# A change to a kernel

A Trainium2 kernel in Tile. Each change is traced through the code before it is run; then its result is given, and at the end why.

## The inputs

From the reference program:

~~~python
D_MODEL = 1024
BATCH = 1
SEQ = 256
DEPTH = 1
MEM_LEN = 256
NSA_HEADS = 8
NSA_GROUPS = 2
NSA_HPG = NSA_HEADS // NSA_GROUPS
NSA_DH = D_MODEL // 16
NSA_WIDTH = NSA_HEADS * NSA_DH
KV_WIDTH = NSA_GROUPS * NSA_DH
CMP_LEN = 32
CMP_STRIDE = 16
SEL_BLOCK = 64
SEL_TOP = 16
WINDOW = 512
NSA_QBLOCK = 64
CONV_WIDTH = D_MODEL // 2
CONV_K = 31
GLA_HEADS = 4
GLA_DK = D_MODEL // 16
GLA_DV = D_MODEL // 8
GLA_RANK = 16
GLA_TAU = 16.0
GLA_CHUNK = 64
REL_BUCKETS = 32
REL_MAX_DIST = 128
XA_HEADS = 4
XA_DH = D_MODEL // XA_HEADS
N_EXPERTS = 32
TOP_K = 4
D_EXPERT = D_MODEL
SWIGLU_ALPHA = 1.702
SWIGLU_LIMIT = 7.0
MOE_BLOCK = 128
N_BRANCH = 3
BRANCH_WIDTH = D_MODEL // 2
DEEPNORM_ALPHA = (2 * DEPTH) ** 0.25
DEEPNORM_BETA = (8 * DEPTH) ** -0.25
IN_SIZES = (NSA_WIDTH, 6 * KV_WIDTH, 3 * NSA_HEADS, 2 * CONV_WIDTH,
            GLA_HEADS * GLA_DK, GLA_HEADS * GLA_DK, GLA_HEADS * GLA_DV, GLA_RANK,
            GLA_HEADS * GLA_DV, N_BRANCH * D_MODEL)
~~~

The reference program's inputs, by name, type and shape:

~~~text
x: float32 [1, 256, 1024]
mem: float32 [1, 256, 1024]
rel_bias: float32 [32, 8]
w_in: float32 [1, 1024, 6952]
cmp_pe: float32 [1, 2, 32, 64]
cmp_w1: float32 [1, 2, 32, 64, 64]
cmp_b1: float32 [1, 2, 64]
cmp_w2: float32 [1, 2, 64, 64]
conv_w: float32 [1, 31, 512]
conv_b: float32 [1, 512]
conv_norm_g: float32 [1, 512]
conv_norm_b: float32 [1, 512]
gla_gate_w: float32 [1, 16, 256]
gla_gate_b: float32 [1, 256]
gla_norm_g: float32 [1, 128]
w_branch: float32 [1, 3, 512, 1024]
w_out: float32 [1, 1024, 1024]
xa_wq: float32 [1, 1024, 1024]
xa_wkv: float32 [1, 1024, 2048]
xa_wo: float32 [1, 1024, 1024]
router_w: float32 [1, 1024, 32]
router_b: float32 [1, 32]
expert_w_gu: float32 [1, 32, 1024, 2048]
expert_b_gu: float32 [1, 32, 2048]
expert_w_down: float32 [1, 32, 1024, 1024]
expert_b_down: float32 [1, 32, 1024]
norm_g: float32 [1, 3, 1024]
norm_b: float32 [1, 3, 1024]
~~~

## The kernel

This version passes the check below. Parts that the changes do not touch are left out, as marked.

~~~python
import math
from contextlib import ExitStack
import numpy as np
import concourse.bass as bass
import concourse.tile as tile
from concourse import mybir
import concourse._compat as _compat
def _warn_once_fixed(msg, *args, **kwargs):
    kwargs.pop("level", None)
_compat.warn_once_per_call_stack = _warn_once_fixed
_compat.log.warn_once_per_call_stack = _warn_once_fixed
try:
# ... lines 13 to 25 left out
P = 128
S = 256
D = 1024
E = 32
CAP = 64
# ... lines 31 to 44 left out
        self.tiles = tiles
# ... lines 46 to 49 left out
class Front:
    def __init__(self, tc, I):
        self.tc, self.nc, self.I = tc, tc.nc, I
        self.after, self.ahead, self.quick, self.pooled = [], [], 1, 0
# ... lines 54 to 72 left out
        at = 0
# ... lines 74 to 90 left out
        with self.tc.high_priority(offset=PRIO):
# ... lines 92 to 158 left out
    def consts(self, cst, keep):
        nc, I = self.nc, self.I
# ... lines 161 to 166 left out
        nc.gpsimd.affine_select(out=self.ident[:], in_=self.ones[:], pattern=[[-1, P]], compare_op=ALU.is_equal,
                                fill=0.0, base=0, channel_multiplier=1)
# ... lines 169 to 189 left out
    def rel_table(self, pool):
        nc, I = self.nc, self.I
# ... lines 192 to 197 left out
        nc.gpsimd.dma_start(oh, I['onehot'])
# ... lines 199 to 213 left out
        nc, I = self.nc, self.I
# ... lines 215 to 227 left out
    def conv_in(self, pool):
        nc, I = self.nc, self.I
# ... lines 230 to 234 left out
        for i in range(2):
            first = self.gate(sg[:, 2 * i:2 * i + 2, :], gb[i][:].rearrange("p (m t) -> p m t", m=2))
# ... lines 237 to 239 left out
        self.cu, self.first = u, first
    def conv_out(self, pool):
# ... lines 242 to 255 left out
        def end():
# ... lines 257 to 277 left out
            for m in range(4):
                nc.scalar.activation(y[:, m, :], y[:, m, :], AF.Identity, scale=cp[:, m, 32:33], bias=cp[:, m, 33:34])
# ... lines 280 to 288 left out
        nc, I = self.nc, self.I
# ... lines 290 to 309 left out
    def misc_in(self, keep, pool):
        nc, I = self.nc, self.I
# ... lines 312 to 318 left out
        with self.tc.issue_after(self.first.ins):
# ... lines 320 to 346 left out
        nc.scalar.activation(az[:], az[:], AF.Ln, bias=self.ones[:, 0:1])
# ... lines 348 to 353 left out
    def gla(self, pool, opool):
        nc, I = self.nc, self.I
        lm = pool.tile([P, 6, 64], I32, name="lm")
        nc.gpsimd.dma_start(lm[:], I['levels'])
        at = pool.tile([P, 2, 4, P], F32, name="gat")
# ... lines 359 to 365 left out
        for lev in range(-1, 8):
            if lev < 0:
                L = R = None
            else:
                hw = 1 << lev
                halves = lambda a: (lambda v: (v[:, :, 0, :], v[:, :, 1, :]))(
# ... lines 372 to 374 left out
                (bl, br), (dl, dr), (xl, xr) = halves(B), halves(dd[:]), halves(xx[:])
                ql, qr = halves(q)
                kl, kr = halves(k)
# ... lines 378 to 448 left out
        nc, I = self.nc, self.I
# ... lines 450 to 507 left out
    def nsa(self, pool, opool, wide):
# ... lines 509 to 512 left out
        def weights(t, br, g):
# ... lines 514 to 519 left out
            for i0 in range(0, 4, hb):
# ... lines 521 to 524 left out
                bias = wide[:, g * 4 + i0:g * 4 + i0 + hb, :]
                bias = bias[:, :, off:off + 225:16] if br == 0 else bias[:, :, off:off + nk]
                nc.vector.tensor_add(s[:, i0:i0 + hb, 0:nk],
                                     b[:].rearrange("p (i k) -> p i k", k=st)[:, 0:hb, 0:nk], bias)
# ... lines 529 to 533 left out
            for i in range(4):
                nc.scalar.activation(s[:, i, 0:nk], s[:, i, 0:nk], AF.Exp, bias=mx[:, i:i + 1], accum_out=cf[:, i:i + 1])
# ... lines 536 to 567 left out
        acc, before, pts = {}, [], []
# ... lines 569 to 584 left out
    def merge(self, pool, merged, br, o, first, last, mh, ml):
        nc, I = self.nc, self.I
        for half in range(2):
# ... lines 588 to 592 left out
            for i in range(2):
# ... lines 594 to 596 left out
                if first:
# ... lines 598 to 631 left out
    def mem_in(self, m):
        mem = self.ring.tile([P, 2, D], F32, name="w")
# ... lines 634 to 640 left out
    def queries(self, xo, q):
        for c in range(2):
            self.four(q[:, 4 * c:4 * c + 4, :], self.projT(self.I['xa_wq'], c * 512, xo), scale=1.0 / 16)
    def values(self, m, v, c):
        b = self.projN(self.I['xa_wkv'], D + c * 512, m)
        for t in range(2):
            self.copy(v[:, t, c * 512:c * 512 + 512], b[t][:])
    def weights(self, pool, q, kT, pr):
        nc = self.nc
        for t in range(2):
# ... lines 651 to 654 left out
            for h2 in range(2):
# ... lines 656 to 663 left out
                for hh in range(2):
                    h = h2 * 2 + hh
                    nc.scalar.activation(p[:, h, :], b[:, hh * S:hh * S + S], AF.Exp, bias=mx[:, h:h + 1],
# ... lines 667 to 684 left out
    def mixed(self, xo, v, pt):
        nc = self.nc
        oh, ol = xo
# ... lines 688 to 694 left out
class Moe:
    def __init__(self, f):
        self.f, self.nc, self.tc, self.I = f, f.nc, f.tc, f.I
    def prepare(self, cst, pool):
        nc, I, f = self.nc, self.I, self.f
# ... lines 700 to 719 left out
        nc.gpsimd.affine_select(out=tri[:], in_=ones[:], pattern=[[1, P]], compare_op=ALU.is_gt, fill=0.0, base=0,
# ... lines 721 to 726 left out
        nc.gpsimd.iota(self.io[:], pattern=[[1, P]], base=1, channel_multiplier=0, allow_small_or_imprecise_dtypes=True)
# ... lines 728 to 739 left out
    def route(self, cst, wk, w, o, into, enter, r, x2h, row):
# ... lines 741 to 761 left out
        def high(t, c):
            nc.scalar.activation(x2h[:, t, cols(c)], r[:, t, cols(c)], AF.Identity, scale=rs(t), bias=shift(t))
# ... lines 764 to 781 left out
        base = wk.tile([P, 2, E], F32, name="base")
        def moved(t):
            nc.vector.tensor_scalar_mul(base[:, t, :], self.rc[:, 0, :], shift(t))
            nc.vector.tensor_add(base[:, t, :], base[:, t, :], self.rc[:, 1, :])
        def largest(t):
            v = lg[:, t, 0:E]
            nc.vector.scalar_tensor_tensor(v, lb[t][:, 0:E], rs(t), base[:, t, :], op0=ALU.mult, op1=ALU.add)
# ... lines 789 to 797 left out
        def between(bank):
# ... lines 799 to 804 left out
        banks = f.out_proj(w, o, enter, {(0, 0): lambda b: rows(0, 0, b), (0, 1): first_rows, (1, 0): between}, into)
# ... lines 806 to 810 left out
        for c in range(2):
            high(1, c)
            nc.scalar.activation(r[:, 1, cols(c)], r[:, 1, cols(c)], AF.Identity, scale=rs(1), bias=shift(1))
# ... lines 814 to 823 left out
        for t in range(2):
            nc.scalar.activation(G[:, t, :], lg[:, t, 0:E], AF.Exp, bias=nm[:, t:t + 1])
# ... lines 826 to 845 left out
    def residual(self, gb, x2):
        nc, f = self.nc, self.f
        for i in range(2):
            dg = self.tile("xno", [P, D])
# ... lines 850 to 871 left out
    def load(self, e, last=False):
        W = {}
        for k in range(8):
            w = self.ring_of()
            self.nc.sync.dma_start(w[:].rearrange("p a b -> p (a b)"), self.I['expert_w_gu'][e, k * P:k * P + P, :])
            W[k] = w[:].rearrange("p a b -> p (a b)")
        for k in (0, 2, 1, 3):
# ... lines 879 to 881 left out
            for a, z in ((0, 1), (1, 2)) if last and k == 3 else ((0, 2),):
                self.nc.sync.dma_start(v[:, a * D:z * D].rearrange("p (j d) -> p j d", j=z - a), rows(a, z))
            for i in range(2):
                W[8 + 2 * k + i] = v[:, i * D:i * D + D]
        return W
    def biases(self, pool):
        nc, I = self.nc, self.I
        self.own = pool
        self.bt = self.tile("ye", [P, 2, 512])
# ... lines 891 to 893 left out
    def setup(self, cst):
        nc, f, t = self.nc, self.f, self.bt
        self.bd = self.tile("xno", [P, D])
# ... lines 897 to 905 left out
    def tile(self, name, shape, dt=F32, bufs=1):
        return (self.own if name == "ye" else self.wk).tile(shape, dt, name=name, bufs=bufs)
    def halves(self, name, n):
        v = self.tile(name, [P, 2, n], F32R)
        return [v[:, t, :] for t in range(2)]
    def onehot(self, pe, parts):
        for t in range(2):
            for e, base, n, c in parts:
                self.nc.vector.tensor_scalar(pe[t][:, c:c + n], self.io[:, 0:n], float(base), self.posm[:, t, e:e + 1],
                                             op0=ALU.add, op1=ALU.is_equal)
        return pe
    def take(self, pe, xn, c):
        b = self.pm.tile([P, 512], F32, name="m")
        n, s = pe[0].shape[1], slice(c * 512, c * 512 + 512)
        for i, (x, t) in enumerate(((self.x2h, 0), (self.x2l, 0), (self.x2h, 1), (self.x2l, 1))):
            self.nc.tensor.matmul(b[0:n, :], pe[t], x[:, t, s], start=(i == 0), stop=(i == 3))
        self.f.copy(xn[0:n, s], b[0:n, :])
    def turn(self, xn, xT, half):
        b = self.pm.tile([P, 512], F32, name="m")
        n = xT.shape[2]
        for i in range(4):
            d = half * 4 + i
            self.f.transpose(b[:, i * n:i * n + n], xn[0:n, d * P:d * P + P])
        for i in range(4):
            self.scaled(xT[:, half * 4 + i, :], b[:, i * n:i * n + n], half * 4 + i, half)
    def scaled(self, out, in_, d, on_dve):
# ... lines 932 to 934 left out
        else:
            self.nc.scalar.activation(out, in_, AF.Identity, scale=g, bias=t)
    def gather_T(self, pe, xT, xT1, j):
# ... lines 938 to 942 left out
        for v in range(2):
            d = 2 * j + v
            self.scaled(xT[:, d, :], b[:, v * S:v * S + P], d, v)
            self.scaled(xT1[:, d, :], b[:, v * S + P:v * S + S], d, v)
    def gather(self, pe, xn, xT):
        for c in range(2):
            self.take(pe, xn, c)
        for half in range(2):
            self.turn(xn, xT, half)
# ... lines 952 to 963 left out
    def gates_of(self, e, pe, w):
        return self.gates_T(self.gates(pe, [(e, 0, c, w) for c in range(0, P, w)], "xTo"), self.tile("pgTo", [P, 2, P]))
    def places(self, blocks):
        return [self.gu() if w == CAP else self.pm.tile([P, 512], F32, name="m") for _, w in blocks]
    def gu(self):
        return [self.pgu.tile([P, 512], F32, name=name) for name in "gu"]
    def up(self, e, W, blocks, gus, between=(), lag=0):
        nc = self.nc
        at = 4
# ... lines 973 to 975 left out
        if blocks[-1][1] != CAP:
# ... lines 977 to 979 left out
        def part(gu, xT, w, k):
            for c in range(4):
                h, j = c % 2, c // 2
                dst = gu[j][w * h:w * h + w, :] if w == CAP else gu[w * c:w * c + w, :]
                nc.tensor.matmul(dst, xT[:, k, :], W[k][:, c * 512:c * 512 + 512], start=(k == 0),
                                 stop=(k == 7 and at != 7), skip_group_check=True)
        def bias(gu, w):
            for j in range(2):
                if w == CAP:
                    nc.tensor.matmul(gu[j][:], pick, self.bg[:, j, :], start=False, stop=(at == 7), skip_group_check=True)
                else:
                    nc.tensor.matmul(gu[:], picks[:, P + 64 - 64 * j:2 * P + 64 - 64 * j], self.bg[:, j, :],
                                     start=False, stop=(at == 7 and j == 1), skip_group_check=True)
        for step in range(8 + lag):
            now = [(gu, xT, w, step - lag * i) for i, (gu, (xT, w)) in enumerate(zip(gus, blocks))]
            for gu, xT, w, k in now:
                if 0 <= k < 8:
                    part(gu, xT, w, k)
            for gu, xT, w, k in now:
                if k == at:
                    bias(gu, w)
            for when, fn in between:
# ... lines 1002 to 1004 left out
    def act(self, gu, w, uc):
        nc = self.nc
        n = 2 * w
        g, u = gu if w == CAP else (gu[0:64, :], gu[64:128, :])
        gc = self.tile("gc", [P, 512])
        sg = self.row(4)
        hs = [slice(0, 256), slice(256, 512)]
        def clip_g(s):
            nc.vector.tensor_scalar_min(gc[0:n, s], g[:, s], 7.0)
            nc.scalar.activation(sg[0:n, s], gc[0:n, s], AF.Sigmoid, scale=1.702)
        def clip_u(s):
            nc.vector.tensor_scalar(uc[0:n, s], u[:, s], 7.0, -7.0, op0=ALU.min, op1=ALU.max)
        def prod(s):
            nc.vector.tensor_mul(gc[0:n, s], gc[0:n, s], sg[0:n, s])
            nc.vector.scalar_tensor_tensor(uc[0:n, s], uc[0:n, s], 1.0, gc[0:n, s], op0=ALU.add, op1=ALU.mult)
        clip_g(hs[0])
        clip_u(hs[0])
        clip_g(hs[1])
        prod(hs[0])
        clip_u(hs[1])
        prod(hs[1])
        return uc
    def pick(self, e):
        pk = self.wk.tile([P, 64], F32, name="pk")
        self.nc.vector.tensor_scalar_mul(pk[:], self.half[:, 32:96], self.sel[:, e:e + 1])
        return pk
    def rows_up(self, W, xT, gu, pk, between=()):
        nc = self.nc
        for k in range(8):
            for c in range(4):
                nc.tensor.matmul(gu[32 * c:32 * c + 32, :], xT[:, k, :], W[k][:, c * 512:c * 512 + 512], start=(k == 0),
                                 stop=(k == 7), skip_group_check=True)
            if k == 4:
                for j in range(2):
                    nc.tensor.matmul(gu[64 * j:64 * j + 64, :], pk[:], self.bg[:, j, :].bitcast(F32), start=False, stop=False,
                                     skip_group_check=True)
            for when, fn in between:
                if when == k:
                    fn()
    def rows_down(self, W, uc, r, between=()):
        nc = self.nc
        hT = self.hT_of(uc, 32)
        pd = self.pm.tile([P, 512], F32, name="m")
        self.down(W, [(hT, 32, pd)], between)
        ye = self.ye[r:r + 32]
        for c in range(2):
            self.f.copy(ye[:, c, :], pd[64 * c + 32:64 * c + 64, :])
        for c in range(2):
            nc.vector.tensor_add(ye[:, c, :], ye[:, c, :], pd[64 * c:64 * c + 32, :])
    def hT_of(self, uc, w):
# ... lines 1055 to 1058 left out
        for i in range(2):
            for j in (2 * i, 2 * i + 1):
                f.transpose(b[:, j * n:j * n + n], uc[0:n, j * P:j * P + P])
            src = b[:, 2 * i * n:(2 * i + 2) * n].rearrange("p (j s) -> p j s", j=2)
            if i:
                nc.vector.tensor_copy(hT[:, 2 * i:2 * i + 2, 0:n], src)
            else:
                f.copy(hT[:, 2 * i:2 * i + 2, 0:n], src)
        return hT
    def down(self, W, blocks, between=()):
        ks = (0, 1, 4, 5, 2, 3, 6, 7)
        for i, k in enumerate(ks):
            h, j = k // 4, k % 4
            for hT, w, pd in blocks:
                for c in range(2):
                    p0 = 64 * c + (0 if w == CAP else 32 * (i % 2))
                    self.nc.tensor.matmul(pd[p0:p0 + w, :], hT[:, j, h * w:h * w + w], W[8 + k][:, c * 512:c * 512 + 512],
                                          start=(i < P // (2 * w)), stop=(i >= 8 - P // (2 * w)), skip_group_check=True)
            for at, fn in between:
                if at == i:
                    fn()
    def combine(self, pgT, ye, alone=False, last=False):
        for t in range(2):
            for c in range(2):
                rows, v = (slice(64 * c, 64 * c + 64), 0) if alone else (slice(0, P), c)
                self.nc.tensor.matmul(self.y[t][c][:], pgT[rows, t, :], ye[rows, v, :], start=False, stop=last,
                                      skip_group_check=True)
    def block_up(self, e, W, xT, w):
        blocks = [(xT, w)]
        gu = self.up(e, W, blocks, self.places(blocks))[0]
        return self.act(gu, w, self.tile("uc", [P, 512], bufs=2))
    def block_down(self, e, W, pe, uc, w, name="xno"):
        pgT = self.gates_of(e, pe, w)
        pd = self.pm.tile([P, 512], F32, name="m")
        self.down(W, [(self.hT_of(uc, w), w, pd)])
        ye = self.tile(name, [P, D])
        self.f.copy(ye[:, 0:512], pd[:])
        self.combine(pgT, ye[:].rearrange("p (c d) -> p c d", c=2), True)
    def run(self, out, split):
        nc, tc, f = self.nc, self.tc, self.f
        compute = [ENG.PE, ENG.Activation, ENG.DVE]
        order = [(i + FIRST) % E for i in range(E)]
        def slots_from(e):
            pe = self.halves("pe", P)
            parts = [(order[e + i], 0, CAP, i * CAP) for i in range(2)]
            gates = [(order[e + i], i * CAP, i * CAP, CAP) for i in range(2)]
            return self.onehot(pe, parts), gates
        def gates_all():
            b = self.pm.tile([P, 512], F32, name="m")
            for t in range(2):
                f.transpose(b[0:E, t * P:t * P + P], self.G[:, t, :])
            nc.vector.tensor_copy(GT, b[0:E, 0:S])
        def bias(t):
            for h in range(2):
                nc.tensor.matmul(self.y[t][h][:], GT[:, t * P:t * P + P], self.bd[0:E, h * 512:h * 512 + 512],
                                 start=False, stop=False, skip_group_check=True)
        def busy():
            b = self.pm.tile([P, 512], F32, name="m")
            for _ in range(8):
                nc.tensor.matmul(b[:], self.x2h[:, 0, 0:P], self.x2h[:, 0, 0:512], start=True, stop=True)
        GT = self.tile("pgTo", [P, 2, P])[0:E, 0:2, :].rearrange("e t p -> e (t p)")
        xT = self.wk.tile([P, 8, P], F32, name="xT0", tag="xn")
        xT1 = self.tile("xT", [P, 8, P])
        pe = [self.wk.tile([P, S], F32R, name="pe0", tag=tag, bufs=n)[:] for tag, n in (("pe", 1), ("pgT", 2))]
        zero = self.wk.tile([1, P], F32R, name="zero", tag="pg")
        nc.vector.tensor_scalar_mul(zero[:], self.io[0:1, :], 0.0)
        for t in range(2):
            nc.vector.tensor_tensor(out=pe[t].rearrange("p (e s) -> p e s", e=4), in0=self.io[:, None, 0:CAP].to_broadcast([P, 4, CAP]),
                                    in1=self.posm[:, t, FIRST:FIRST + 4, None].to_broadcast([P, 4, CAP]), op=ALU.is_equal)
        self.gate()
        self.cnt = self.mcst.tile([1, E + 1], I32, name="cnt")
        nc.vector.tensor_copy(self.cnt[:, 0:E], self.cf[:])
        nc.vector.tensor_reduce(self.cnt[:, E:E + 1], self.cf[:], axis=AX.X, op=ALU.max)
        xT2 = xT, xT1
        self.gather_T(pe, *xT2, 0)
        for t in range(2):
            for c in range(2):
                nc.tensor.matmul(self.y[t][c][:], zero[:], self.x2h[0:1, t, c * 512:c * 512 + 512], start=True, stop=False,
                                 skip_group_check=True)
        split()
        parts = [(order[e], e * CAP, e * CAP, CAP) for e in range(2)]
        pe0 = pe
        done, counts = None, {}
        def count(e):
# ... lines 1143 to 1150 stand in the diff
                gb, x2 = (self.ring_of(True)[:].rearrange("p a b -> p (a b)").rearrange("p (t d) -> p t d", t=2) for _ in range(2))
                self.residual(gb, x2)
            x = order[e]
            W = self.load(x, e == E - 1)
            first, end, lead = e == 0, e == E - 1, e % 2 == 0
            c = 0 if lead else CAP
            ahead = not lead and not end
            hooks, pk = [], self.pick(x)
            n = counts.pop(e)
            if lead:
                pg = self.gates(pe, parts)
                pgT = self.tile("pgT", [P, 2, P], bufs=2)
                hooks.append((5, lambda: self.gates_T(pg, pgT)))
            if ahead:
                pe1, parts1 = slots_from(e + 1)
                if e > 1:
                    xn1 = self.tile("xn", [P, D])
            if first:
                for j, at in ((1, 0), (2, 2), (3, 4)):
                    hooks.append((at, lambda j=j: self.gather_T(pe0, *xT2, j)))
                hooks.append((5, gates_all))
            if e in (MID + 2, MID + 4):
                self.add(x2, (e - MID) // 2 - 1)
                if e == MID + 2:
                    for i, name in enumerate(('norm_g', 'norm_b')):
                        nc.gpsimd.dma_start(x2[i:i + 1, 0, :], self.I[name][2:3, :])
            if e == MID + 6:
                self.last_rows(gb, x2[0:2, 0, :])
# ... lines 1179 to 1188 stand in the diff
                if ahead and e > 1:
                    for h in range(2):
                        self.take(pe1, xn1, h)
                if done:
                    self.combine(*done)
            def turns():
# ... lines 1195 to 1226 stand in the diff
                engines = compute + [ENG.SP]
                most = nc.values_load(self.cnt[0:1, E:E + 1], engines=engines, min_val=0, max_val=S)
            if not lead:
                done = pgT, self.ye[:]
            if ahead:
                pe, parts = pe1, parts1
                xT = xT1
        self.combine(*done, last=True)
        with tc.If(most > 96, label="rest"):
# ... lines 1236 to 1241 stand in the diff
        return xTo
    def remainder(self, e, engines):
        n = self.nc.values_load(self.cnt[0:1, e:e + 1], engines=engines, min_val=0, max_val=S)
        with self.tc.If(n > 96):
            W = self.load(e)
            for base in (96, 160, 224):
                w = min(CAP, S - base)
                pe = self.onehot([v[:, 0:w] for v in self.halves("pe", P)], [(e, base, w, 0)])
                xT = self.tile("xT", [P, 8, P])[:, :, 0:w]
                self.gather(pe, self.tile("xn", [P, D]), xT)
                self.block_down(e, W, pe, self.block_up(e, W, xT, w), w)
    def finish(self, gb, o, out):
        nc, f, y = self.nc, self.f, self.y
        mv = self.tile("mv", [P, 2, 4])
        mean, rs, shift = (lambda t, i=i: mv[:, t, i:i + 1] for i in (0, 2, 3))
        part = lambda t, a, z: y[t][a // 512][:, a % 512:a % 512 + z - a]
        def shifted(t):
            nc.vector.scalar_tensor_tensor(shift(t), mean(t), -1.0, rs(t), op0=ALU.mult, op1=ALU.mult)
        for t in range(2):
            st = self.tile("st", [P, 2, 6], bufs=2)
            for c in range(2):
                nc.vector.bn_stats(st[:, c, :], y[t][c][:])
                if t and not c:
                    shifted(0)
            nc.vector.bn_aggr(mv[:, t, 0:2], st[:])
            f.rpow(self.wk, rs(t), mv[:, t, 1:2], 1e-5, 1)
        for own, t, a, z in FIN:
            s, v = slice(a, z), o[:, t, a:z]
            if own:
                nc.vector.scalar_tensor_tensor(v, part(t, a, z), mean(t), gb[:, 0, s], op0=ALU.subtract, op1=ALU.mult)
                nc.vector.scalar_tensor_tensor(v, v, rs(t), gb[:, 1, s], op0=ALU.mult, op1=ALU.add)
            else:
                if t:
                    shifted(1)
                nc.scalar.activation(v, part(t, a, z), AF.Identity, scale=rs(t), bias=shift(t))
                for i, op in enumerate((ALU.mult, ALU.add)):
                    nc.gpsimd.tensor_tensor(out=v, in0=v, in1=gb[:, i, s], op=op)
        for t, a, z in FIO:
            nc.sync.dma_start(out[t * P:t * P + P, a:z], o[:, t, a:z])
def hybrid_layer(tc, I, out):
    nc = tc.nc
    f = Front(tc, I)
    with ExitStack() as top:
        cst = top.enter_context(tc.tile_pool(name="cst", bufs=1))
        f.ring = top.enter_context(tc.tile_pool(name="ring", bufs=R0, side="right"))
        f.dram = top.enter_context(tc.tile_pool(name="dram", bufs=1, space=DRAM))
        front = ExitStack()
        f.ps_s = front.enter_context(tc.tile_pool(name="ps_s", bufs=4, space=PSUM, side="right"))
        psb = ExitStack()
        f.ps_b = psb.enter_context(tc.tile_pool(name="ps_b", bufs=4, space=PSUM))
        f.wsp = front.enter_context(tc.tile_pool(name="wsp", bufs=2))
        mix = ExitStack()
        keep = mix.enter_context(tc.tile_pool(name="keep", bufs=1))
        f.consts(cst, keep)
        xn = f.ring.tile([P, 2, D], F32, name="w")
        xv = I['x'].rearrange("(t p) d -> p t d", p=P)
        for c in range(2):
            for t in range(2):
                nc.sync.dma_start(xn[:, t, c * 512:c * 512 + 512], xv[:, t, c * 512:c * 512 + 512])
            if c == 0:
                f.ahead = [f.fetch(I['w_in'], 0, GATE0, 512, parts=4)]
        with tc.high_priority(offset=2 * PRIO):
            f.x = f.to_T(xn, 8, keep, "x")
        f.after = [f.x[0][0:1, k, 0:4, None] for k in (7, 3)]
        outs = mix.enter_context(tc.tile_pool(name="outs", bufs=2))
        mgp = mix.enter_context(tc.tile_pool(name="mgp", bufs=2))
        conv, glas = ExitStack(), ExitStack()
        nsa1 = mix.enter_context(tc.tile_pool(name="nsa1", bufs=1))
        glap = glas.enter_context(tc.tile_pool(name="glap", bufs=1))
        convp = conv.enter_context(tc.tile_pool(name="convp", bufs=1, side="right"))
        f.conv_in(convp)
        rows3 = keep.tile([19, P], F32, name="rows3")
        nc.sync.dma_start(rows3[0:2, :], I['gla_gate_b'].rearrange("a (m p) -> (a m) p", p=P))
        nc.sync.dma_start(rows3[2:3, :], I['cmp_b1'].rearrange("k d -> (k d)")[None, :])
        for i, name in enumerate(('norm_g', 'norm_b')):
            nc.sync.dma_start(rows3[3 + 8 * i:11 + 8 * i, :], I[name][1, :].rearrange("(k p) -> k p", p=P))
        f.rowc = cst.tile([P, 19], F32, name="rowc")
        b = f.bank()
        with tc.issue_after(f.last.ins):
            f.transpose(b[:, 0:19], rows3[:])
# ... lines 1322 to 1337 left out
        with tc.high_priority(offset=2 * PRIO):
# ... lines 1339 to 1356 left out
        with tc.tile_pool(name="resp", bufs=1, reuse_waits="tile") as rp:
            gb = rp.tile([P, 2, D], F32, name="gb")
            f.bcast_rows(gb[:, 0, :], I['norm_g'][0:1, :])
            f.bcast_rows(gb[:, 1, :], I['norm_b'][0:1, :])
            res = rp.tile([P, 2, D], F32, name="res")
# ... lines 1362 to 1378 left out
        xo = eight(region("xoh", F32R)), eight(region("xol", F32R))
        xap = xa.enter_context(tc.tile_pool(name="xap", bufs=1, reuse_waits="tile"))
        f.four(kT[:, 0:4, :], k0)
        f.to_T(x1, 8, into=xo)
        f.four(kT[:, 4:8, :], f.keys(1, mem))
        f.queries(xo, q)
# ... lines 1385 to 1391 left out
        f.mixed(xo, v, pt)
        x2h = x2pool.tile([P, 2048], F32R, name="w")[:].rearrange("p (t d) -> p t d", t=2)
        manual = lambda: top.enter_context(tc.manual_schedule())
        with tc.tile_pool(name="rtp", bufs=1, reuse_waits="tile") as rtp:
            moe.route(cst, rtp, I['xa_wo'], xo, last, manual, x1, x2h, row)
# ... lines 1397 to 1406 left out
        moe.wk = wk = mo.enter_context(tc.tile_pool(name="wk", bufs=1, reuse_waits="tile"))
        moe.pgu = mo.enter_context(tc.tile_pool(name="pgu", bufs=1, space=PSUM, side="right", reuse_waits="tile"))
        moe.pm = mo.enter_context(tc.tile_pool(name="pm", bufs=2, space=PSUM, side="right", reuse_waits="tile"))
# ... lines 1410 to 1431 left out
def _constants():
# ... lines 1433 to 1439 left out
    onehot = (np.arange(33)[:, None] == bucket[None, :]).astype(np.float32)
# ... lines 1441 to 1446 left out
    return {'onehot': onehot, 'levels': levels}
# ... lines 1448 to 1458 left out
def kernel(**inputs):
# ... lines 1460 to 1467 left out
    out = nc.dram_tensor("out_0_dram", (1, S, D), F32, kind="ExternalOutput").ap()
# ... lines 1469 to 1472 left out
~~~

## The check

Each version is built for the chip and then run in the instruction-level simulator with its race detector on. The run must end, and the outputs must be finite and agree with the reference within bounds. A version can fail by a data race, a semaphore race, a deadlock, NaN or inf, wrong values, a read of memory that it has not written, or a refusal by the build. The simulator fills memory that was never written with NaN and refuses most reads of bytes that still belong to an earlier tile. Tile gives a tile its slot at its first write; tiles of one tag take their slots in the order in which the code first writes them, while other ready work may be reordered; a deadlock over slots is found when the kernel is built. The race detector takes semaphore waits and drains, with what follows from them, as order. Queue order serves between TensorE's matmuls and transposes, except in the row-tile case below; on another engine it does not order a compute instruction's write after an earlier compute instruction's read, whatever the distance. It also counts as data races, when nothing orders them, two engines on one PSUM bank and 32-partition quadrant, reads included; two matmuls from different row tiles of one tiling mode into one bank and quadrant; and two Pool instructions in which different Q7 cores both read or both write the same 16 partitions, the cores being counted from each operand's start partition. A wait on an engine's compute instruction covers its earlier compute instructions. Most reads of SBUF or PSUM bytes last written under another tensor's name are refused, padding included.

## Change 1, to the kernel above

~~~diff
--- before.py
+++ after.py
@@ -1143,8 +1143,6 @@
             counts[e] = nc.values_load(self.cnt[0:1, order[e]:order[e] + 1], engines=compute, min_val=0, max_val=S)
         def soon(label):
             tc.mark_branch_hint_location(label, "LikelyTaken", engines=[ENG.PE])
-        self.ye = self.tile("ye", [P, 2, 512])
-        nc.gpsimd.memset(self.ye[:], 0.0)
         count(0)
         for e in range(E):
             if e == MID:
@@ -1179,10 +1177,6 @@
             if not end:
                 count(e + 1)
             bank, other = self.gu()
-            self.rows_up(W, xT[:, :, c:c + 32], bank, pk, hooks)
-            if first:
-                for t in range(2):
-                    bias(t)
             following = "rest" if end else f"more{e + 1}"
             product = lambda gu: self.act(gu, 32, self.tile("uc", [P, 512], bufs=2))
             def middle():
@@ -1195,32 +1189,53 @@
                 if ahead and e > 1:
                     return [(4, lambda: self.turn(xn1, xT1, 0)), (6, lambda: self.turn(xn1, xT1, 1))]
                 return []
-            def few():
+            def upper(gu, i, between=()):
+                self.rows_up(W, xT[:, :, c + 32 * i:c + 32 * i + 32], gu, pk, between)
+            if first:
+                with tc.If(n > 32):
+                    self.early(x, W, 32)
+                    with tc.If(n > CAP):
+                        self.early(x, W, CAP)
+                upper(bank, 0, hooks)
+                for t in range(2):
+                    bias(t)
                 soon(following)
+                self.ye = self.tile("ye", [P, 2, 512])
+                nc.vector.memset(self.ye[:], 0.0)
                 uc = product(bank)
                 middle()
                 self.rows_down(W, uc, c, turns())
-            def more(third):
-                uc = product(bank)
-                if third:
+            else:
+                with tc.If(n > 32, label=f"more{e}") as some:
+                    soon(f"most{e}")
+                    upper(bank, 0, hooks)
                     peo = self.onehot(self.halves("peo", 32), [(x, CAP, 32, 0)])
-                self.rows_up(W, xT[:, :, c + 32:c + 64], other, pk)
-                uc2 = product(other)
-                middle()
-                if not third:
+                    uc = product(bank)
+                    upper(other, 1)
+                    uc2 = product(other)
+                    with tc.If(n > CAP, label=f"most{e}") as many:
+                        xo, xTo = self.tile("xno", [P, D]), self.tile("xTo", [P, 8, 32])
+                        for h in range(2):
+                            self.take(peo, xo, h)
+                        middle()
+                        for h in range(2):
+                            self.turn(xo, xTo, h)
+                        self.rows_up(W, xTo, bank, pk)
+                        self.rows_down(W, uc, c, turns())
+                        rest = product(bank)
+                        self.rows_down(W, uc2, c + 32)
+                        self.block_down(x, W, peo, rest, 32)
+                    with many.Else():
+                        soon(following)
+                        middle()
+                        self.rows_down(W, uc, c, turns())
+                        self.rows_down(W, uc2, c + 32)
+                with some.Else():
                     soon(following)
-                self.rows_down(W, uc, c, turns())
-                self.rows_down(W, uc2, c + 32)
-                if third:
-                    rest = self.block_up(x, W, self.over_take(peo), 32)
-                    self.block_down(x, W, peo, rest, 32)
-            with tc.If(n > 32, label=f"more{e}") as some:
-                with tc.If(n > CAP) as many:
-                    more(True)
-                with many.Else():
-                    more(False)
-            with some.Else():
-                few()
+                    upper(bank, 0, hooks)
+                    uc = product(bank)
+                    middle()
+                    self.rows_down(W, uc, c, turns())
             if done and lead:
                 done = None
             if end:
@@ -1236,6 +1251,10 @@
             for e in range(E):
                 self.remainder(e, engines)
         self.finish(gb, x2, out)
+    def early(self, e, W, base):
+        peo = self.onehot(self.halves("peo", 32), [(e, base, 32, 0)])
+        rest = self.block_up(e, W, self.over_take(peo, "ye"), 32)
+        self.block_down(e, W, peo, rest, 32, "ye")
     def over_take(self, peo, name="xno"):
         xo, xTo = self.tile(name, [P, D]), self.tile("xTo", [P, 8, 32])
         self.gather(peo, xo, xTo)
~~~

### Trace

1. The diff, in order.
   - Hunk 1 removes the tile `self.ye` (tag "ye", `[P, 2, 512]`) and its Pool memset before the loop.
   - Hunk 2 removes the unconditional `rows_up` into `bank` and the two `bias(t)` calls for expert 0.
   - Hunk 3 adds `upper`. For e = 0 it runs `early` in Ifs, then `upper`, `bias`, a DVE memset of a new `self.ye`, `product`, `middle` and `rows_down`.
   - Hunk 3, for e >= 1, puts everything under `more{e}`, with a nested `most{e}` If/Else, and touches tags "peo", "uc", "xno", "xTo", "g" and "u".
   - Hunk 4 adds `early`, which uses tag "ye" for both the gathered rows and the down result.

2. Tag "ye" at e = 0. `tile` sends "ye" to `self.own`, with bufs=1. `self.bt` was its earlier tile, and `setup` takes it as `t`. `early(x, W, 32)` writes `xo` in "ye", and `turn` reads it. `block_down(..., "ye")` then writes a second "ye", which `combine` reads. `early(x, W, CAP)` repeats this. Only afterwards does `nc.vector.memset(self.ye[:], 0.0)` write the final tile. No early tile is read after it, so one slot serves. A `[P, D]` F32 tile has the same bytes as `[P, 2, 512]`.

3. Does any reader meet `self.ye` before the memset? At e = 0 `done` is None, so `middle` does not combine. `rows_down` writes rows 0 to 31 after the memset. Rows 32 to 63 remain zero, and expert 1 starts at row c = 64. The first combine is at e = 2. Every byte is written first, under that name.

4. Is expert 0 counted once? `onehot` compares `io + base` with `posm`. The `pe0` path takes slots 1 to 32 for `upper(bank, 0)`. Early base 32 takes 33 to 64, and base 64 takes 65 to 96. `pgT` still has gates for slots 33 to 64, but these multiply zero rows of `ye`. The remainder begins at base 96. With n = 70 the three parts cover 32 + 32 + 6, with no overlap.

5. `self.bd` lives in "xno" until `bias(t)`, which now comes after `early`. `early` takes "ye" instead, so "xno" is untouched. `GT` is a tile of tag "pgTo", first written by `gates_all` in hook 5 of `upper`. `early`'s `gates_of` writes its own "pgTo" earlier and its last read is in `combine`. A slot is given at the first write, so the order is early's tile, then GT.

6. `xT` (`xT0`, tag "xn") has d = 0, 1 from `gather_T(..., 0)`. Hooks at 0, 2 and 4 write d = 2 to 7 just before k needs them: at k = 1 the rows d = 2, 3 exist, and k = 4 needs d = 4, 5, written at 2. `early` takes its token rows only from `x2h`, `x2l` and its own `xTo`. `y` was opened by the `zero` matmul with `start=True`, so its combine with `start=False` adds onto cleared values. By the Trainium skill's PSUM page a matmul without the first flag adds where the bit is set, which is the case here.

7. `pk` is written before `early` and read after it. Lines 973 to 975 and 977 to 979 of `up`, which form `picks`, are left out, so a clash of tags there cannot be judged.

8. For e >= 1 the hooks are emitted in both branches. At e = 2, `pg` is written before the If and read in either branch. `pgT` has bufs=2: pgT of e = 0 is held until `middle` at e = 2, and the new one takes the slot of `pe0[1]`, whose last read was at e = 0. At e = 4 the slot of e = 0's tile is free. That tag does not run out.

9. `turns` at e = 3 overwrites `xT1`, which is the same tile as `xT` (set by `xT = xT1` at e = 1). Every `upper` of that expert stands before the `rows_down` that holds these hooks, in all three paths. Tile orders the write after the reads.

10. PSUM in the many path: `bank` is written by `upper`, read by `product(bank)`, rewritten by `rows_up(W, xTo, bank, pk)` and read by `product(bank)` again. `bank` and `other` are one tile each, with no new slot asked for. `xTo` is `[P, 8, 32]` and the output rows are `32 * c`, as `act` with w = 32 expects: g in rows 0 to 63, u in rows 64 to 127. All operands are legal.

11. Tag "uc" has bufs=2. For e >= 1 with n > 32:
   - `uc = product(bank)` takes slot 0.
   - `uc2 = product(other)` takes slot 1.
   - Both are written before `with tc.If(n > CAP, ...) as many`.
   - Inside many: `self.rows_down(W, uc, c, turns())`, then `rest = product(bank)`, a third tile of "uc".

   Is slot 0 free at `rest`? On the many path alone, `hT_of(uc)` has read it by then.

12. Tile traces both branches, however. After many comes `with many.Else():` with `self.rows_down(W, uc, c, turns())` and `self.rows_down(W, uc2, c + 32)`. These are accessors of the same two tiles, later in the code. The release of a tile depends on all its accessors, so slot 0 and slot 1 are both released only after the Else body.

13. Could the release stand in the many branch? The first write of `rest` in `clip_u(hs[0])`, a `tensor_scalar` into `uc[0:n, s]`, needs a slot now. Its release needs Else instructions, and the Else is scheduled only after the If body. The body cannot be left before `rest` is written. This is a cycle over slots: two slots, both held, a third asked for. It exists at e = 1, whatever the value of n.

14. Does the old code have the same pattern? `more(third)` made `uc` and `uc2` inside each branch, so their last reads were `rows_down` in that branch, before `block_up` asked for the third. Here the two `product` calls were hoisted above the nested If, and `rest` remained below. The old pattern therefore gives no cover.

15. The other tags in that branch: `peo` is written outside and read only in many. "xno" is `xo`, read by `turn`, then the `ye` of `block_down`. "xTo" is read by `rows_up`, then reused by the gates. Neither has a reader in the Else. `xn1` is first written by `middle` in each branch, with one tile in total. Only "uc" exceeds its slots.

16. Weighing. The data flow, the zero rows, the PSUM flags and the `xT` overwrite all hold. The fault met first would be at the build: the third "uc" tile inside many waits for a release that follows reads in many's Else. The uncertainty is whether the builder can end a tile's life per branch; the printed lines show no sign of it. The forecast is a slot deadlock found when the kernel is built.

Verdict before the run: it deadlocks (chance of passing: 36 in 100).

### Result

The version deadlocked.

~~~text
DeadlockException: Deadlock detected!
Tile uc_5235 (needed by I-5240, InstTensorScalarPtr from kernel.py::1016) is waiting for a slot of tag 'uc' (without tag= or offset=, a tile's tag is its name) of pool 'wk' (bufs=2); all of that tag's slots are held by uc_5079, uc_5126.
If the tiles on a line above must be live at the same time, raise bufs= for their tag or give some of them another tag.
  line 1488, in kernel: with _tile.TileContext(nc) as tc:
~~~

## Trying a fix

Steps 11 to 13 found this: uc_5235 is `rest`, first written by `clip_u` at line 1016, and uc_5079 and uc_5126 are `uc` and `uc2`, filling bufs=2. `rest` needs a slot without readers in the Else; "xno" is free once `turn` has read `xo`.

~~~diff
--- before.py
+++ after.py
@@ -1223,5 +1223,5 @@
                         self.rows_up(W, xTo, bank, pk)
                         self.rows_down(W, uc, c, turns())
-                        rest = product(bank)
+                        rest = self.act(bank, 32, self.tile("xno", [P, 512]))
                         self.rows_down(W, uc2, c + 32)
                         self.block_down(x, W, peo, rest, 32)
~~~

`rest` follows `xo` in "xno", and `hT_of` reads it before `block_down` first writes its own "xno" tile, so the three lives do not overlap and none reaches the Else. The size is at most that of the slot, so no space is added. The risk left is a fault in unprinted helpers, or a later slot or data fault hidden by the deadlock; the printed tags show none, so passing is the likelier outcome. Chance of passing: 80 in 100.

The patched version passed the check.

The run confirms that the slot cycle is gone and that the check's inputs meet no second fault; the patched version was not run on a chip. The patch cures the fault. It gives up no overlap: `rest` already depends on `turn` through `xTo`, and the copy into `block_down`'s "xno" tile already depends on `hT_of`. Raising bufs=2 for tag "uc", in `product` and in `block_up` alike, is another place, but its space is not proven.

## Why change 1 failed

The deciding rule comes from the message, read with the code: a tile cannot be first written while every slot of its tag is held, and a release depends on all accessors of a tile, in both branches. When a tile is first written above the If/Else, reads in the Else therefore hold its slot throughout the If body.

Before change 1, `more(third)` created both tiles inside each branch, and their last reads, in `rows_down`, preceded the `block_up` that asked for the third.

On a chip. The build stops while the instructions are being ordered, so no program exists and nothing reaches a chip.

The trace in hindsight. The forecast was right. Steps 12 and 13 decided it and hold, and step 14 correctly showed why the old nesting was safe.

The result settles the doubt of step 16, whether the builder might end a tile's life per branch: it does not free these two in time. The message does not print the expert, so "It exists at e = 1" in step 13 rests on the code alone. Step 7 rested on left-out lines. The slot counts of steps 2, 5, 8 and 15 agree with the patched version, which keeps those lines, except that "xno" now also holds `rest`.

To carry over. When tiles are first written above an If/Else and still read in the Else, or after both branches, count them as held throughout the If body, even if the If body has already read them for the last time on its own path, and check that any further tile of the same tag first written inside it still finds one of the tag's bufs.
